# A change to a kernel

A Trainium2 kernel in Tile. Each change is traced through the code before it is run; then its result is given, and at the end why.

## The inputs

From the reference program:

~~~python
D_MODEL = 1024
BATCH = 1
SEQ = 1024
DEPTH = 1
CTX_LEN = 256
GRID_W = 64
GDN_HEADS = 4
GDN_HEAD_DIM = 128
GDN_WIDTH = GDN_HEADS * GDN_HEAD_DIM
CONV_W = 5
CHUNK = 64
ROPE_BASE = 10000.0
NA_HEADS = 8
NA_HEAD_DIM = 64
NA_WIDTH = NA_HEADS * NA_HEAD_DIM
NA_ROWS = 8
NA_COLS = 16
MIX_WIDTH = GDN_WIDTH + NA_WIDTH
IN_COLS = 4 * GDN_WIDTH + 4 * GDN_HEADS + 3 * NA_WIDTH
N_EXPERTS = 16
CAPACITY_FACTOR = 2
D_EXPERT = 1024
EPS = 1e-6
kernel_name = 'hybrid_gdn_natten_ec_dit_block'
_drawn_inputs = setup_inputs
def setup_inputs(seed: int = 0) -> dict:
    key = jax.random.key(seed)
    ks = jax.random.split(key, 20)
    f32 = jnp.float32
    nrm = lambda k, shape, s: jax.random.normal(k, shape, f32) * s
    D = D_MODEL
    dt = jnp.exp(jax.random.uniform(ks[11], (DEPTH, 2, GDN_HEADS), f32, math.log(1e-3), math.log(1e-1)))
    return {
        'x': nrm(ks[0], (BATCH, SEQ, D), 1.0),
        'c': nrm(ks[1], (BATCH, D), 1.0),
        'ctx': nrm(ks[2], (BATCH, CTX_LEN, D), 1.0),
        'c_ctx': nrm(ks[3], (D,), 1.0),
        'w_mod': nrm(ks[4], (DEPTH, D, 6 * D), 0.5 * D ** -0.5),
        'b_mod': nrm(ks[5], (DEPTH, 6 * D), 0.02),
        'norm_mix': 1.0 + nrm(ks[6], (DEPTH, D), 0.1),
        'norm_ffn': 1.0 + nrm(ks[7], (DEPTH, D), 0.1),
        'w_in': nrm(ks[8], (DEPTH, D, IN_COLS), D ** -0.5),
        'conv_qkv': nrm(ks[9], (DEPTH, CONV_W, 3 * GDN_WIDTH), CONV_W ** -0.5),
        'a_log': jnp.log(jax.random.uniform(ks[10], (DEPTH, 2, GDN_HEADS), f32, 1.0, 16.0)),
        'dt_bias': dt + jnp.log(-jnp.expm1(-dt)),
        'gdn_norm': 1.0 + nrm(ks[12], (DEPTH, GDN_HEAD_DIM), 0.1),
        'na_rpb': nrm(ks[13], (DEPTH, NA_HEADS, 2 * NA_ROWS - 1, 2 * NA_COLS - 1), 0.2),
        'w_out': nrm(ks[14], (DEPTH, MIX_WIDTH, D), MIX_WIDTH ** -0.5),
        'w_router': nrm(ks[15], (DEPTH, D, N_EXPERTS), D ** -0.5),
        'w_gate': nrm(ks[16], (DEPTH, N_EXPERTS, D, D_EXPERT), D ** -0.5),
        'w_up': nrm(ks[17], (DEPTH, N_EXPERTS, D, D_EXPERT), D ** -0.5),
        'w_down': nrm(ks[18], (DEPTH, N_EXPERTS, D_EXPERT, D), D_EXPERT ** -0.5),
        'final_norm': 1.0 + nrm(ks[19], (D,), 0.1),
    }
def setup_inputs(seed=0):
    import zlib
    import numpy as np
    out = dict(_drawn_inputs(seed))
    spreads = {}
    factors = {'ctx': 2.694,
     'b_mod': 3.59,
     'norm_ffn': 3.024,
     'a_log': 3.766,
     'gdn_norm': 4.137,
     'na_rpb': 8.0}
    for name, (base, spread) in spreads.items():
        noise = np.random.default_rng([zlib.crc32(name.encode()), seed]).standard_normal(out[name].shape)
        drawn = base * np.exp(spread * noise) if base else spread * noise
        out[name] = __import__('jax').numpy.asarray(drawn.astype(out[name].dtype))
    for name, factor in factors.items():
        out[name] = (out[name] * factor).astype(out[name].dtype)
    return out
~~~

## The kernel

This version passes the check below. Parts that the changes do not touch are left out, as marked.

~~~python
from itertools import islice
from contextlib import ExitStack, nullcontext
import concourse.bass as bass
import concourse.tile as tile
from concourse import mybir
FT = mybir.dt.float32
FR = mybir.dt.float32r
BF = mybir.dt.bfloat16
I32 = mybir.dt.int32
U32 = mybir.dt.uint32
AF = mybir.ActivationFunctionType
OP = mybir.AluOpType
AX = mybir.AxisListType
PSUM = bass.MemoryType.PSUM
DRAM = bass.MemoryType.DRAM
D = 1024
T = 1024
TC = 256
TA = T + TC
KD = 8
GH = 4
NH = 8
W = 64
NE = 16
# ... lines 25 to 27 left out
NEG = -1.0e30
def bc(ap, n):
    return ap.to_broadcast([ap.shape[0], n])
class Kern:
    def __init__(self, tc, a, out, dbg=None, upto=99):
# ... lines 33 to 37 left out
        order = [("w_gate", 0), ("w_up", 0)]
        for e in range(1, NE - 1):
            order += [("w_gate", e), ("w_down", e - 1), ("w_up", e)]
        order += [("w_gate", NE - 1), ("w_up", NE - 1), ("w_down", NE - 2), ("w_down", NE - 1)]
        self.pieces = ((*x, q) for x in order for q in range(4))
        self.raws, self.seq_no = [], 0
    def dump(self, name, ap):
        if name in self.dbg:
            self.nc.sync.dma_start(self.dbg[name], ap)
    def split(self, hi, lo, src):
        self.nc.scalar.activation(hi, src, AF.Copy)
        return self.nc.vector.tensor_tensor(lo, src, hi, op=OP.subtract)
    def weight(self, pool, src, n, tag, bufs=2):
        nc = self.nc
        w = pool.tile([128, KD, n], FT, name=tag + "f", tag=tag + "f", bufs=1)
# ... lines 53 to 60 stand in the diff
        mm(out, ah, bh, start=start, stop=False)
        mm(out, al, bh, start=False, stop=False)
        return mm(out, ah, bl, start=False, stop=stop)
    def behind(self, f):
        if self.tail is None:
            self.tail = f()
        else:
            with self.tc.issue_after(self.tail.ins):
                self.tail = f()
    def rsqrt(self, x):
        self.nc.gpsimd.tensor_tensor(x, x, self.mhalf[:x.shape[0], :x.shape[1]], op=OP.pow)
    def run(self):
# ... lines 73 to 79 left out
        self.modrow = d([4, D], FT, name="modrow")
# ... lines 81 to 83 left out
        self.yna = d([3, 128, T], FT, name="yna")
        self.kTd = d([10, 128, GH * 128], FT, name="kTd")
        self.qTd = d([8, 128, GH * 128], FT, name="qTd")
        self.knd = d([10, 128, GH * 128], FT, name="knd")
        self.vnd = d([10, 128, GH * 128], FT, name="vnd")
        self.sgd = d([GH, 128, T], FT, name="sgd")
        self.attd = d([2, 8, 128, GH * 128], FT, name="attd")
        self.Ttd = d([2, 10, 128, GH * 128], FT, name="Ttd")
        self.od = d([2, 8, 128, GH * 128], FT, name="od")
        self.x1d = d([T, D], FT, name="x1d")
        self.h2d = d([T, D + NE], FT, name="h2d")
        hpool = self.pool("hT")
        self.hp = hpool.__enter__()
        self.hTh = self.hp.tile([128, KD, TA], FR, name="hTh")
        self.hTl = self.hp.tile([128, KD, TA], FR, name="hTl")
        gwpool = self.pool("gw")
        self.gw = gwpool.__enter__()
        jpool = ExitStack()
# ... lines 102 to 110 stand in the diff
        self.groups = [w[4 * k + h] for k in (1, 0, 2) for h in range(GH)] + [
            self.a[("w_naq", "w_nak")[x[1]]][x[0]] if x[1:] else w[12 + x[0]] for _, *x in self.work]
        self.ahead = [self.weight(self.gw, self.groups.pop(0), 128, "gw")]
        self.pps = jpool.enter_context(self.pool("prps", space=PSUM, side="right"))
        self.fillers = self.filling(pj, self.pps)
        gpool, self.es_na, self.es_mo, self.es_mix = ExitStack(), ExitStack(), ExitStack(), ExitStack()
        self.gp = gpool.enter_context(self.pool("gdn", side="right"))
        self.stage_gdn_proj()
        mps.__exit__(None, None, None)
        mpool.__exit__(None, None, None)
# ... lines 121 to 128 left out
            wpool.__exit__(None, None, None)
        self.es_mo.close()
        self.es_mix.close()
        gpool.close()
        es.close()
    def consts(self):
        nc, c = self.nc, self.cons
        self.ident = c.tile([128, 128], FT, name="ident")
        nc.gpsimd.memset(self.ident, 1.0)
        nc.gpsimd.affine_select(self.ident, self.ident, pattern=[[-1, 128]], compare_op=OP.is_equal,
# ... lines 139 to 145 stand in the diff
        s4 = c.tile([128, 2, 4], FT, name="s4")
        nc.gpsimd.memset(s4, 1.0)
        nc.gpsimd.affine_select(s4, s4, pattern=[[-1, 2], [-32, 4]], compare_op=OP.is_equal, fill=0.0,
                                base=0, channel_multiplier=1)
        nc.vector.tensor_reduce(self.sel, s4, axis=AX.X, op=OP.add)
        self.osc = c.tile([128, 8, GH], FT, name="osc")
    def stage_in(self):
        tc, nc, a = self.tc, self.nc, self.a
        hh, hl = self.hTh, self.hTl
# ... lines 155 to 162 stand in the diff
            bm = p.tile([128, 6 * KD], FT, name="bm")
            nc.scalar.dma_start(bm, a["b_mod_t"])
# ... lines 165 to 197 stand in the diff
                if i < 8:
                    nc.sync.dma_start(xt, a["x"].rearrange("(r b c) d -> b r c d", r=16, b=8)[i])
                else:
                    nc.sync.dma_start(xt, a["ctx"][(i - 8) * 128:(i - 7) * 128])
                xts.append(xt)
                if i == 0:
                    for k in range(KD):
                        vf = p.tile([128, 528], FT, name="vf", bufs=2)
                        nc.sync.dma_start(vf, a["w_nav"][:, k])
                        self.split(vh[:, k], vl[:, k], vf)
            def front(i):
                xt, s = xts[i], i // 8
                sl = slice(i * 128, i * 128 + 128)
                r = p.tile([128, 1], FT, name="rs", bufs=4)
                sq = p.tile([128, D], BF, name="sq", bufs=1)
                nc.scalar.activation(sq, xt, AF.Square, accum_out=r)
                nc.vector.tensor_scalar(r, r, 1.0 / D, EPS, op0=OP.mult, op1=OP.add)
                self.rsqrt(r)
                nc.vector.tensor_scalar(xt, xt, r, None, op0=OP.mult)
                for q in range(2):
                    tp = ps.tile([128, 4, 128], FT, name="xtp", bufs=2)
                    hx = p.tile([128, 4, 128], FT, name="hx", bufs=2)
                    for j in range(4):
                        k = 4 * q + j
                        nc.tensor.transpose(tp[:, j], xt[:, k * 128:(k + 1) * 128], self.ident)
                    for j in range(4):
                        k = 4 * q + j
                        sc, sh = aff[:, 0, s, k:k + 1], aff[:, 1, s, k:k + 1]
                        if q == 0:
                            nc.scalar.activation(hx[:, j], tp[:, j], AF.Identity, scale=sc, bias=sh)
                        else:
                            nc.vector.tensor_scalar(hx[:, j], tp[:, j], sc, sh, op0=OP.mult, op1=OP.add)
                    ks = slice(4 * q, 4 * q + 4)
                    self.split(hh[:, ks, sl], hl[:, ks, sl], hx)
            def values(i):
                sl = slice(i * 128, i * 128 + 128)
                nv = p.tile([128, 512], FT, name="nv", bufs=2)
                ab = p.tile([128, 2, 8], FT, name="ab", bufs=2)
                for j in range(2):
                    acc = ps.tile([128, 512], FT, name="vproj", bufs=4)
                    js = slice(j * 264, j * 264 + 264)
                    for k in range(KD):
                        self.mm3(acc[:, :264], hh[:, k, sl], hl[:, k, sl], vh[:, k, js], vl[:, k, js], k == 0,
                                 k == KD - 1)
                    nc.scalar.activation(nv[:, j * 256:j * 256 + 256], acc[:, :256], AF.Copy)
                    nc.vector.tensor_copy(ab[:, j], acc[:, 256:264])
                nc.sync.dma_start(self.navd[i], nv)
                dst = self.abd[:T].rearrange("(r b c) d -> b r c d", r=16, b=8)[i] if i < 8 else self.abd[sl]
                nc.sync.dma_start(dst, ab.rearrange("p j d -> p (j d)"))
            front(0)
            front(1)
            for i in range(10):
# ... lines 250 to 278 stand in the diff
            wh, wl = self.weights()
            for c0, n in self.LAT + (((T, TC),) if args[1:] == [1] else ()):
                acc = ps.tile([128, 512], FT, name="proj", bufs=4)
                for k in range(KD):
                    self.behind(lambda: self.mm3(acc[:, :n], wh[:, k], wl[:, k], self.hTh[:, k, c0:c0 + n],
                                                 self.hTl[:, k, c0:c0 + n], k == 0, k == KD - 1))
                    if k == KD - 1:
                        f(p, acc, c0, n, *args)
                    yield
    def fill(self, n=1):
        for _ in range(n):
            next(self.fillers, None)
    def na_out(self, p, acc, c0, n, pr, t):
        nc = self.nc
        hi = p.tile([128, 512], FR, name="pst", bufs=3)
        lo = p.tile([128, 512], FR, name="pst", bufs=3)
        if t == 0:
            nc.scalar.activation(hi, acc, AF.Copy, scale=0.125)
            nc.vector.scalar_tensor_tensor(lo, acc, 0.125, hi, op0=OP.mult, op1=OP.subtract)
        else:
            nc.scalar.activation(hi[:, :n], acc[:, :n], AF.Copy)
            nc.vector.tensor_tensor(lo[:, :n], acc[:, :n], hi[:, :n], op=OP.subtract)
        nc.sync.dma_start(self.nqk[pr, t, 0, :, c0:c0 + n], hi[:, :n].bitcast(FT))
        nc.sync.dma_start(self.nqk[pr, t, 1, :, c0:c0 + n], lo[:, :n].bitcast(FT))
    def gate_out(self, p, acc, c0, n, h):
        nc = self.nc
        sg = p.tile([128, 512], FT, name="pst", bufs=3)
        nc.scalar.activation(sg.rearrange("p (r b c) -> p b r c", r=16, b=4), self.blk(acc), AF.Silu)
        dst = self.sgd[h].rearrange("p (r c) -> p r c", c=W)[:, :, c0 // 16:c0 // 16 + 32]
        nc.scalar.dma_start(dst, sg.rearrange("p (r c) -> p r c", c=32))
    def weights(self):
        w = self.ahead.pop(0)
        if self.groups:
            self.ahead.append(self.weight(self.gw, self.groups.pop(0), 128, "gw"))
        return w
    def project(self, ps, lens, tag, bufs):
        wh, wl = self.weights()
        outs = []
        for c0, n in lens:
            acc = ps.tile([128, 512], FT, name=tag, bufs=bufs)
            for k in range(KD):
                self.mm3(acc[:, :n], wh[:, k], wl[:, k], self.hTh[:, k, c0:c0 + n], self.hTl[:, k, c0:c0 + n],
                         k == 0, k == KD - 1)
            outs.append(acc)
        return outs
    LAT = ((0, 512), (512, 512))
    @staticmethod
    def seq(t, half):
        return t.rearrange("p (r b c) -> p b r c", r=16, b=8)[:, 4 * half:4 * half + 4]
    @staticmethod
    def blk(acc):
        return acc.rearrange("p (b r c) -> p b r c", b=4, r=16)
    def stage_gdn_proj(self):
        tc, nc, a, gp = self.tc, self.nc, self.a, self.gp
        self.ssk = gp.tile([128, 10, GH], FT, name="ssk")
        ssq = gp.tile([128, 8, GH], FT, name="ssq")
        nk = gp.tile([128, 10, GH], FT, name="nk")
        eps = gp.tile([128, 1], FT, name="eps")
        nc.gpsimd.memset(eps, EPS)
        with ExitStack() as st:
            p = st.enter_context(self.pool("gpp"))
            ps = st.enter_context(self.pool("gpps", space=PSUM))
            cw = p.tile([128, 12, 5], FT, name="cw")
            nc.sync.dma_start(cw, a["conv_t"])
            cos = p.tile([128, T], FT, name="cos")
# ... lines 344 to 425 stand in the diff
            self.dump("qT", self.qTd)
            self.dump("kT", self.kTd)
            self.dump("ssk", flat(self.ssk))
            self.dump("osc", flat(self.osc))
            self.dump("vnd", self.vnd)
            self.dump("knd", self.knd)
    def decays(self, p, ps):
        nc, a, gp = self.nc, self.a, self.gp
        ab = p.tile([128, 10, 16], FT, name="abt")
        nc.sync.dma_start(ab, self.abd.rearrange("(n p) d -> p n d", p=128))
# ... lines 436 to 440 left out
        nc.vector.tensor_tensor(z[:, 0], ab[:, :, 0:8], dtb, op=OP.add)
# ... lines 442 to 444 left out
        nc.scalar.activation(t, t, AF.Exp, scale=-1.0)
        nc.scalar.activation(t, t, AF.Ln, bias=1.0)
        nc.vector.scalar_tensor_tensor(t, z, 0.0, t, op0=OP.max, op1=OP.add)
# ... lines 448 to 450 left out
        nc.scalar.activation(lk, self.ssk, AF.Ln)
# ... lines 452 to 458 left out
        nc.gpsimd.affine_select(tri[:, 0], tri[:, 0], pattern=[[1, 128]], compare_op=OP.is_ge, fill=0.0, base=0,
                                channel_multiplier=-1)
        nc.gpsimd.affine_select(tri[:, 1], tri[:, 1], pattern=[[-1, 128]], compare_op=OP.is_ge, fill=0.0, base=0,
                                channel_multiplier=1)
        acc = ps.tile([128, 512], FT, name="A", bufs=4)
        def sums():
            for d in range(2):
                nc.tensor.matmul(acc[:, d * 40:d * 40 + 40], tri[:, d], g[:, d], start=True, stop=True)
            return nc.tensor.matmul(acc[:, 80:160], self.one, g.rearrange("p d n h -> p (d n h)"), start=True,
                                    stop=True)
        self.behind(sums)
        dec = gp.tile([128, 6, 2, 10, GH], FT, name="dec")
        gc, lb, neg, egl, kds, eg = (dec[:, i] for i in range(6))
        flat = lambda x: x.rearrange("p d n h -> p (d n h)")
        nc.vector.tensor_copy(flat(gc), acc[:, 0:80])
        lnb = t[:, 1].rearrange("p n (d h) -> p n d h", d=2)
        for d in range(2):
            nc.vector.scalar_tensor_tensor(lb[:, d], lnb[:, :, d], -1.0, lk, op0=OP.mult, op1=OP.subtract)
        nc.vector.tensor_tensor(flat(kds), acc[:, 80:160], flat(gc), op=OP.subtract)
        nc.vector.tensor_tensor(flat(kds), flat(kds), flat(lb), op=OP.add)
        nc.scalar.activation(flat(egl), acc[:, 80:160], AF.Exp)
        nc.scalar.activation(flat(kds), flat(kds), AF.Exp)
        nc.scalar.activation(flat(eg), flat(gc), AF.Exp)
        nc.vector.tensor_scalar(flat(neg), flat(eg), -1.0, None, op0=OP.mult)
        self.dec = dec
    def stage_core(self, gpool, jpool, gwpool, hpool):
        tc, nc, a = self.tc, self.nc, self.a
        with ExitStack() as ct:
# ... lines 487 to 490 left out
            self.fill(16)
# ... lines 492 to 494 left out
            for d, sg in enumerate((1, -1)):
                nc.gpsimd.affine_select(self.past[:, d], self.past[:, d], pattern=[[sg, 128]], compare_op=OP.is_ge,
                                        fill=NEG, base=0, channel_multiplier=-sg)
# ... lines 498 to 504 left out
            self.fill(6)
            for n in b0:
                for _ in self.prep(n):
                    self.fill(1)
            preps = (x for n in b1 for x in self.prep(n))
            def during0(s):
                if s % 6 != 5:
                    next(preps, None)
                self.fill(2)
            X = self.invert(b0, during0)
            for _ in preps:
                self.fill(2)
# ... lines 517 to 519 left out
            def ahead(key, src, uses=1):
                t = self.pp.tile([128, GH, 128], FT, name="_".join(map(str, key)))
                nc.sync.dma_start(t.rearrange("p h j -> p (h j)"), src)
                self.kept[key] = t, uses
            for n in (8, 9):
                ahead(("vn", n), self.vnd[n], 2)
                ahead(("kn", n), self.knd[n], 2)
            for n in (9, 8):
                ahead(("kT", n), self.kTd[n])
            self.fill(16)
            merges = self.merges(b0, X)
            next(merges)
            def during1(s):
                self.fill(next(merges, 0))
            X = self.invert(b1, during1)
            for n in merges:
                self.fill(n)
            for d, n in ((0, 8), (1, 9)):
                ahead(("Tt", d, n), self.Ttd[d, n])
            for k in self.merges(b1, X):
                self.fill(k)
# ... lines 541 to 544 left out
        self.S, parts = {}, {}
        order = ((8, 9, 0, 1, 2, 3, 4, 5, 6, 7), (9, 8, 7, 6, 5, 4, 3, 2, 1, 0))
        turns = ((0, "k"), (2, "q"), (1, "k"), (0, "y"), (2, "a"), (1, "y"), (0, "q"), (0, "s"), (1, "s"), (0, "a"))
        def scan(i, between=lambda: None, after=lambda: None):
            parts.update({d: self.scan(q, sps, d, order[d][i], i == 0, i == 9) for d in range(2)})
# ... lines 550 to 557 left out
        while next(self.fillers, 0) is None:
            scan(i, lambda: self.fill(2 if i < 1 else 1))
# ... lines 560 to 571 left out
        for j in range(i, 10):
            scan(j, after=lambda: next(some, None))
# ... lines 574 to 586 left out
        for j in range(32):
            k, fs = (j // 4 + 4) % 8, slice(j % 4 * 256, j % 4 * 256 + 256)
# ... lines 589 to 591 left out
            nc.gpsimd.tensor_tensor(self.wol[:, k, fs], wof, self.woh[:, k, fs], op=OP.subtract)
            if j % 2:
                next(blocks, None)
        for _ in blocks:
            pass
        self.dump("yna", self.yna)
        es.close()
    def prep(self, n):
        nc, p, ps = self.nc, self.p, self.ps
        lat = n < 8
        flat = lambda t: t.rearrange("p h j -> p (h j)")
        kT = self.pp.tile([128, GH, 128], FT, name="kT", bufs=2)
        nc.sync.dma_start(flat(kT), self.kTd[n])
        if lat:
            qT = self.pp.tile([128, GH, 128], FT, name="qT", bufs=2)
            nc.sync.dma_start(flat(qT), self.qTd[n])
        E = []
        for d in range(2):
            row = ps.tile([128, GH, 128], FT, name="A", bufs=4)
            self.behind(lambda: [nc.tensor.transpose(row[:, h], bc(self.dec[:, 0, d, n, h:h + 1], 128), self.ident)
                                 for h in range(GH)][-1])
            e = self.pp.tile([128, GH, 128], FT, name="E", bufs=4)
            for h in range(GH):
                g, lb = (self.dec[:, i, d, n, h:h + 1] for i in range(2))
                nc.vector.scalar_tensor_tensor(e[:, h], row[:, h], g, self.past[:, d], op0=OP.subtract, op1=OP.min)
                nc.scalar.activation(e[:, h], e[:, h], AF.Exp, bias=lb)
            E.append(e)
            yield
        kk = self.mm4(kT, kT)
        M = p.tile([128, GH, 128], FT, name="M", bufs=10)
        nc.gpsimd.tensor_tensor(M, E[0], E[1], op=OP.add)
        yield
        if lat:
            qq = self.mm4(kT, qT)
        yield
        nc.vector.tensor_tensor(M, M, kk, op=OP.mult)
        self.U[n] = M
        if lat:
# ... lines 630 to 632 left out
            yield
    def mm4(self, lhs, rhs):
        o = self.ps.tile([128, GH, 128], FT, name="A", bufs=4)
        self.behind(lambda: [self.nc.tensor.matmul(o[:, h], lhs[:, h], rhs[:, h], start=True, stop=True)
                             for h in range(GH)][-1])
        return o
    def invert(self, chunks, during):
        nc, p = self.nc, self.p
        blk = lambda name: p.tile([128, 32, 32], FT, name=name, tag="inv", bufs=9)
        Dg = blk("Dg")
        nc.gpsimd.memset(Dg, 0.0)
        for ci, n in enumerate(chunks):
            M = self.U[n]
            for b in range(4):
                r = slice(32 * b, 32 * b + 32)
                nc.vector.tensor_copy(Dg[r, 4 * ci:4 * ci + 4], M[r, :, r])
        L = blk("Lb")
        nc.vector.transpose(L.rearrange("p i j -> p (i j)"), Dg.rearrange("p u i -> p i u"))
        X = [blk(f"X{d}") for d in range(2)]
# ... lines 652 to 654 left out
        for s in range(31):
            for d in range(2):
                if d == 0:
                    j, rows, cols = s, slice(s + 1, 32), slice(0, s + 1)
                else:
                    j, rows, cols = 31 - s, slice(0, 31 - s), slice(31 - s, 32)
# ... lines 661 to 664 left out
                eng.tensor_tensor(tv, L[:, rows, j:j + 1].to_broadcast([128, nr, ncol]),
                                        X[d][:, j:j + 1, cols].to_broadcast([128, nr, ncol]), op=OP.mult)
                eng.tensor_tensor(X[d][:, rows, cols], X[d][:, rows, cols], tv, op=OP.subtract)
            during(s)
        out = {}
        for d in range(2):
            xn, xt = blk(f"XN{d}"), blk(f"XT{d}")
            nc.vector.transpose(xn.rearrange("p u c -> p c u"), X[d].rearrange("p i c -> p c i"))
            nc.vector.transpose(xt.rearrange("p u i -> p i u"), X[d])
            out["N", d], out["T", d] = xn, xt
        return out
    def merges(self, chunks, X):
# ... lines 677 to 679 left out
        B = [slice(32 * b, 32 * b + 32) for b in range(4)]
        t = [{} for _ in chunks]
        def neg(dst, src):
            nc.scalar.activation(dst, src, AF.Copy, scale=-1.0)
        def negv(dst, src):
            nc.vector.tensor_scalar(dst, src, -1.0, None, op0=OP.mult)
        def first(i):
            us = slice(4 * i, 4 * i + 4)
            Tt = t[i]["T"] = self.Ts[2 * (self.Tsi % 2):2 * (self.Tsi % 2) + 2]
            self.Tsi += 1
            for b, r in enumerate(B):
                copy(P1[r, :, r], X["N", b % 2][r, us])
                nc.scalar.activation(Q1[r, :, r], X["T", 1 - b % 2][r, us], AF.Copy)
            for b, r in enumerate(B):
                for d in range(2):
                    nc.gpsimd.tensor_scalar(Tt[d][r, :, r], X["T", d][r, us], 1.0, 0.0, op0=OP.mult, op1=OP.add)
        def left(i, key, P):
            v = mm4(self.U[chunks[i]], P)
            V = t[i][key] = p.tile([128, GH, 128], FT, name="V", bufs=2)
            nc.scalar.activation(V, v, AF.Copy)
# ... lines 700 to 702 left out
        def second(i):
            us = slice(4 * i, 4 * i + 4)
            w, wt, Tt = t[i]["w"], t[i]["wt"], t[i]["T"]
# ... lines 706 to 709 left out
            for b, r in enumerate(B):
                nc.scalar.activation(Q2[r, :, r], X["T", 1 - b // 2][r, us], AF.Copy)
# ... lines 712 to 717 left out
        def done(i):
            wt, Tt = mm4(t[i]["V2"], Q2), t[i]["T"]
# ... lines 720 to 724 left out
        yield 4
        left(0, "V1", P1)
        yield 1
        right(0)
        second(0)
        for i in range(len(chunks)):
# ... lines 731 to 734 left out
            yield 1
            left(i, "V2", P2)
            yield 1
            if more:
                right(i + 1)
                yield 1
# ... lines 741 to 743 left out
            yield 1
    def na_blocks(self):
        nc, p = self.nc, self.np
        nav = p.tile([128, 10, 512], FT, name="nav")
        def load(pr):
            later = lambda: self.tc.issue_after(self.last_od) if self.last_od else nullcontext()
            bias = p.tile([128, 2560], FT, name="bias", bufs=2)
            with later():
                nc.gpsimd.dma_start(bias, self.a["na_bias"][pr])
            Q, KK = [], []
            ops.append((Q, KK, bias))
            for i in range(2):
                yield
                with later():
                    me = slice(i * 64, i * 64 + 64)
# ... lines 759 to 761 left out
                    for t in range(2):
                        x = p.tile([128, T], FR, name=f"Q{t}{i}", bufs=2)
                        nc.gpsimd.dma_start(x, self.nqk[pr, 0, t, me, 0:T].unsqueeze(0).to_broadcast([2, 64, T]))
                        Q.append(x)
            hs = slice(pr * 128, pr * 128 + 128)
            with later():
                nc.gpsimd.dma_start(nav[:, :, hs], self.navd[:, :, hs].rearrange("n p d -> p n d"))
        lag, turned, ops = [], [], []
        yield from load(0)
        yield
        for _ in range(4):
            yield
        for pr in range(4):
            yT = (self.yt if pr % 2 else p).tile([128, T], FT, name="yT")
            for b in range(8):
# ... lines 777 to 781 left out
                if b == (2 if pr else 4) and pr < 3:
                    for _ in load(pr + 1):
                        pass
                yield
        for x in lag:
            turned.append(self.na_turn(p, self.nps, *x))
            self.na_values(p, self.nps, nav, *turned.pop(0))
            yield
        self.na_values(p, self.nps, nav, *turned.pop(0))
        yield
    @staticmethod
    def na_span(b):
        lo, hi = max(b - 1, 0), min(b + 1, 7)
        return lo, hi - lo + 1
    def na_scores(self, p, ps, b, Q, KK, bias):
        nc = self.nc
        lo, nb = self.na_span(b)
        n = 128 * nb
        qs = slice(128 * b, 128 * b + 128)
        bo = 0 if nb == 3 else (1024 if b == 0 else 1792)
        sm = p.tile([128, 2, 2], FT, name="sm", bufs=8)
        S = ps.tile([128, 1536], FT, name="S", bufs=1)
        P = []
        def products():
            for i in range(2):
                lat = S[:, 512 - n:512] if i == 0 else S[:, 1024:1024 + n]
                con = S[:, 512:768] if i == 0 else S[:, 768:1024]
                for out, kap in ((lat, KK[i][:, 128 * lo:128 * lo + n]), (con, KK[i][:, T:])):
                    nc.tensor.matmul(out, Q[2 * i][:, qs], kap, start=True, stop=False)
                    r = nc.tensor.matmul(out, Q[2 * i + 1][:, qs], kap, start=False, stop=True)
            return r
        self.behind(products)
        for i in range(2):
            pt = p.tile([128, 640], FT, name="P", bufs=8)
            s0, b0 = (512 - n, bo) if i == 0 else (768, bo + n)
            nc.vector.tensor_tensor_reduce(pt[:, :n + TC], S[:, s0:s0 + n + TC], bias[:, b0:b0 + n + TC], 1.0, NEG,
# ... lines 818 to 820 left out
        for i in range(2):
            nc.scalar.activation(P[i][:, :n + TC], P[i][:, :n + TC], AF.Exp, bias=sm[:, i, 0:1],
                                 accum_out=sm[:, i, 1:2])
# ... lines 824 to 827 left out
    def na_turn(self, p, ps, pr, b, yT, P):
        nc = self.nc
        lo, nb = self.na_span(b)
        nch = nb + 2
        PT = [p.tile([128, 640], FT, name="PT", bufs=4) for i in range(2)]
        chunks = [(i, j) for i in range(2) for j in range(nch)]
        for c0 in range(0, 2 * nch, 4):
            part = chunks[c0:c0 + 4]
            tp = ps.tile([128, 4, 128], FT, name="tp", bufs=self.tpb)
            self.behind(lambda: [nc.tensor.transpose(tp[:, g], P[i][:, j * 128:(j + 1) * 128], self.ident)
                                 for g, (i, j) in enumerate(part)][-1])
            for i in range(2):
                js = [(g, j) for g, (h, j) in enumerate(part) if h == i]
                if js:
                    (g0, j0), m = js[0], len(js)
                    dst = PT[i][:, j0 * 128:(j0 + m) * 128]
                    nc.scalar.activation(dst, tp[:, g0:g0 + m].rearrange("p g t -> p (g t)"), AF.Copy)
        return pr, b, yT, PT
    def na_values(self, p, ps, nav, pr, b, yT, PT):
        nc = self.nc
        lo, nb = self.na_span(b)
        nch = nb + 2
        y = ps.tile([128, 4, 128], FT, name="tp", bufs=self.tpb)[:, 0]
        def products():
            for i in range(2):
                h = 2 * pr + i
                for j in range(nch):
                    kb = j if i == 0 else (j - 2) % nch
                    vb = lo + kb if kb < nb else 8 + kb - nb
                    r = nc.tensor.matmul(y[i * 64:i * 64 + 64], nav[:, vb, h * 64:h * 64 + 64],
                                         PT[i][:, j * 128:(j + 1) * 128], start=j == 0, stop=j == nch - 1,
                                         tile_position=(0, i * 64))
            return r
# ... lines 861 to 869 left out
        S = self.S.get(d)
# ... lines 871 to 943 left out
        nc.scalar.activation(sq, x, AF.Square, accum_out=r)
# ... lines 945 to 947 left out
    def stage_mix_out(self):
# ... lines 949 to 955 left out
        rows = lambda t, r: t[r:r + NE]
        groups = (0, 1), (2, 3), (4, 5), (6,), (7,)
        def place(n, at):
            g, t = next((g, x.index(n)) for g, x in enumerate(groups) if n in x)
            for h in range(2):
                nc.scalar.activation(rows(cand[g % 2], 64 * t + 32 * h), at[:, 64 * h:64 * h + 64], AF.Copy,
                                     scale=1.0 if (n > 0) == (h > 0) else -1.0)
# ... lines 963 to 971 left out
        def ranked_halves(g, nt):
            r = 64 * nt - 16
            src, dst = cand[g % 2][0:r], done[g % 2][0:r]
# ... lines 975 to 981 left out
        def ranked_tiles(g, nt):
            dst = done[g % 2]
# ... lines 984 to 993 left out
        with ExitStack() as st:
            p = st.enter_context(self.pool("mop"))
            ps = st.enter_context(self.pool("mops", space=PSUM))
            wh, wl = self.woh, self.wol
# ... lines 998 to 1004 left out
                o = p.tile([128, 2, GH, 128], FT, name="of", bufs=2)
# ... lines 1006 to 1029 left out
            def gated(n):
                yh, yl, ov, sg = ys[n]
                tp = ps.tile([128, GH, 128], FT, name="otp", bufs=1)
# ... lines 1033 to 1036 left out
            def projected(n, f, j0, j1):
                yh, yl = ys[n][:2]
                if j0 == 0:
                    yos[n, f] = ps.tile([128, 512], FT, name="yo", bufs=4)
                fs = slice(f * 512, f * 512 + 512)
                self.behind(lambda: [self.mm3(yos[n, f], yh[:, k], yl[:, k], wh[:, k, fs], wl[:, k, fs], k == 4, k == 3)
                                     for k in KS[j0:j1]][-1])
# ... lines 1044 to 1067 left out
            def transposed(n, f):
                if f == 0:
                    hTs[n] = p.tile([128, KD, 128], FT, name="h2T")
                tp = ps.tile([128, 4, 128], FT, name="htp", bufs=2)
# ... lines 1072 to 1112 left out
            def columns(x, fn):
                for q in range(2):
                    tp = ps.tile([128, 4, 128], FT, name="htp", bufs=2)
# ... lines 1116 to 1194 left out
    def top(self):
        tc, nc, tk = self.tc, self.nc, self.tk
        C, L = self.best
        with self.pool("tops", space=PSUM) as ps:
# ... lines 1199 to 1223 left out
            def prefix(o, x):
                nc.tensor.matmul(o, tri, x, start=True, stop=False)
                for j in range(7):
                    src = x[:, j * NE:j * NE + NE].rearrange("p (o e) -> p o e", o=1).to_broadcast([128, 7 - j, NE])
# ... lines 1228 to 1238 left out
    def raw(self):
# ... lines 1240 to 1249 left out
    def stage_moe(self):
        tc, nc, a, tk = self.tc, self.nc, self.a, self.tk
        NS = 5
        with ExitStack() as st:
# ... lines 1254 to 1256 left out
            idx, xs = {}, {}
            self.used = 0
            def piece(name, e, q, parts=1):
# ... lines 1260 to 1265 left out
                hl = [[p.tile([128, D], FR, name=x, bufs=NS) for x in ("wh", "wl")] for j in range(2)]
                for c, j in ((c, j) for c in range(parts) for j in range(2)):
                    cs = slice(c * D // parts, (c + 1) * D // parts)
# ... lines 1269 to 1275 left out
            def transposed(x):
                xh = p.tile([128, KD, 128], FR, name="xh", bufs=3)
                xl = p.tile([128, KD, 128], FR, name="xl", bufs=3)
                for q in range(2):
                    tp = ps.tile([128, 4, 128], FT, name="tp", bufs=2)
# ... lines 1281 to 1304 left out
                o = ps.tile([128, 4, 128], FT, name="tp", bufs=2)
# ... lines 1306 to 1356 left out
            fn = p.tile([128, D], FT, name="fn")
# ... lines 1358 to 1365 left out
            yh = p.tile([128, D], FR, name="wh", bufs=NS)
            yl = p.tile([128, D], FR, name="wl", bufs=NS)
# ... lines 1368 to 1394 left out
                    o = [ps.tile([128, 4, 128], FT, name="tp", bufs=2).rearrange("p k t -> p (k t)") for f in range(2)]
# ... lines 1396 to 1420 left out
def na_bias(rpb):
# ... lines 1422 to 1427 left out
    for b, c0, n in ((1, 0, 24), (0, 0, 16), (7, 48, 16)):
        q = 8 * b + np.arange(8)
        k = (c0 + np.arange(n)).reshape(-1, 1, 8)
        cs = np.clip(q - 8, 0, 48)[:, None, None, None]
# ... lines 1432 to 1439 left out
def rope_tables():
# ... lines 1441 to 1445 left out
    sin = np.concatenate([-np.sin(ang[0]), np.sin(ang[0]), -np.sin(ang[1]), np.sin(ang[1])], 1)
# ... lines 1447 to 1495 left out
~~~

## The check

Each version is built for the chip and then run in the instruction-level simulator with its race detector on. The run must end, and the outputs must be finite and agree with the reference within bounds. A version can fail by a data race, a semaphore race, a deadlock, NaN or inf, wrong values, a read of memory that it has not written, or a refusal by the build. The simulator fills memory that was never written with NaN and refuses most reads of bytes that still belong to an earlier tile. Tile gives a tile its slot at its first write; tiles of one tag take their slots in the order in which the code first writes them, while other ready work may be reordered; a deadlock over slots is found when the kernel is built.

## Change 1, to the kernel above

~~~diff
--- before.py
+++ after.py
@@ -53,8 +53,7 @@
         nc.sync.dma_start(w, src)
         hi = pool.tile([128, KD, n], FR, name=tag + "h", tag=tag + "h", bufs=bufs)
         lo = pool.tile([128, KD, n], FR, name=tag + "l", tag=tag + "l", bufs=bufs)
-        nc.scalar.activation(hi, w, AF.Copy)
-        nc.gpsimd.tensor_tensor(lo, w, hi, op=OP.subtract)
+        self.split(hi, lo, w)
         return hi, lo
     def mm3(self, out, ah, al, bh, bl, start=True, stop=True):
         mm = self.nc.tensor.matmul
@@ -102,9 +101,11 @@
         pj = jpool.enter_context(self.pool("prj"))
         mpool = self.pool("mrp")
         self.mp = mpool.__enter__()
+        self.st32 = self.mp.tile([128, KD, 32], FT, name="st32")
+        nc.gpsimd.memset(self.st32, 0.0)
+        self.stage_in()
         mps = self.pool("mrps", space=PSUM)
         self.mps = mps.__enter__()
-        self.stage_in()
         w = self.a["w_gdn"]
         attn = [(self.na_out, pr, t) for pr in range(4) for t in range(2)]
         self.work = attn[:6] + [(self.gate_out, h) for h in range(GH)] + attn[6:]
@@ -139,7 +140,6 @@
                                 fill=0.0, base=0, channel_multiplier=1)
         self.mhalf = c.tile([128, 32], FT, name="mhalf")
         nc.gpsimd.memset(self.mhalf, -0.5)
-        self.cs = c.tile([128, KD], FT, name="cs")
         self.one = c.tile([128, 128], FT, name="one")
         nc.gpsimd.memset(self.one, 1.0)
         self.sel = c.tile([128, 2], FT, name="sel")
@@ -155,8 +155,6 @@
         with ExitStack() as st:
             p = st.enter_context(self.pool("modp"))
             ps = st.enter_context(self.pool("modps", space=PSUM))
-            st32 = p.tile([128, KD, 32], FT, name="st32")
-            nc.gpsimd.memset(st32, 0.0)
             cc = p.tile([128, 2, KD], FT, name="cc")
             nc.scalar.dma_start(cc[:, 0], a["c_t"])
             nc.scalar.dma_start(cc[:, 1], a["cc_t"])
@@ -165,33 +163,20 @@
             nm = p.tile([128, KD], FT, name="nm")
             nc.scalar.dma_start(nm, a["norm_mix_t"])
             for i in range(2):
-                nc.scalar.activation(st32[:, :, i], cc[:, i], AF.Silu)
-            nc.vector.tensor_copy(self.cs, st32[:, :, 0])
+                nc.scalar.activation(self.st32[:, :, i], cc[:, i], AF.Silu)
             aff = p.tile([128, 2, 2, KD], FT, name="aff")
             msd = ps.tile([128, 2, KD, 2], FT, name="msd")
-            for half in range(2):
-                ks = slice(4 * half, 4 * half + 4)
-                for seg in (1, 0):
-                    c0 = seg * D + half * 512
-                    acc = self.mps.tile([128, 512], FT, name="macc", bufs=1)
-                    for kk in range(2):
-                        w = self.mp.tile([128, 4, 512], FT, name="wmr", bufs=3)
-                        nc.sync.dma_start(w, a["w_mod"][kk * 512:kk * 512 + 512, c0:c0 + 512].rearrange(
-                            "(k p) n -> p k n", p=128))
-                        for g in range(4):
-                            nc.tensor.matmul(acc[32 * g:32 * g + 32], st32[:, 4 * kk + g], w[:, g],
-                                             start=kk == 0, stop=kk == 1, tile_position=(0, 32 * g))
-                    m = p.tile([128, 512], FT, name="nv", bufs=2)
-                    nc.scalar.activation(m, acc, AF.Copy)
+            for seg in (1, 0):
+                m = self.modulation(p, ps, "vproj", 4, seg)
+                for half in range(2):
+                    r = slice(64 * half, 64 * half + 64)
                     for j in range(4):
-                        nc.tensor.matmul(msd[:, seg, 4 * half + j], m[:, j * 128:(j + 1) * 128], self.sel, start=True,
-                                         stop=True)
-                for i in range(2):
-                    nc.vector.tensor_tensor(aff[:, 0, i, ks], msd[:, 1, ks, i], bm[:, KD + 4 * half:KD + 4 * half + 4],
-                                            op=OP.add)
-                    nc.vector.scalar_tensor_tensor(aff[:, 0, i, ks], aff[:, 0, i, ks], 1.0, nm[:, ks], op0=OP.add,
-                                                   op1=OP.mult)
-                    nc.vector.tensor_tensor(aff[:, 1, i, ks], msd[:, 0, ks, i], bm[:, ks], op=OP.add)
+                        nc.tensor.matmul(msd[:, seg, 4 * half + j], m[r, j * 128:(j + 1) * 128], self.sel[r],
+                                         start=True, stop=True)
+            for i in range(2):
+                nc.vector.tensor_tensor(aff[:, 0, i], msd[:, 1, :, i], bm[:, KD:2 * KD], op=OP.add)
+                nc.vector.scalar_tensor_tensor(aff[:, 0, i], aff[:, 0, i], 1.0, nm, op0=OP.add, op1=OP.mult)
+                nc.vector.tensor_tensor(aff[:, 1, i], msd[:, 0, :, i], bm[:, 0:KD], op=OP.add)
             xts, vl, vh = [], p.tile([128, KD, 528], FR, name="vl"), p.tile([128, KD, 528], FR, name="vh")
             for i in range(10):
                 xt = p.tile([128, D], FT, name="xt", bufs=5)
@@ -250,29 +235,40 @@
                 if i < 8:
                     front(i + 2)
                 values(i)
-                if i in (4, 6, 8):
-                    self.mod_row(i // 2 - 2)
-    def mod_row(self, j):
-        nc, p = self.nc, self.mp
-        c0 = 2 * D + j * 512
-        t = p.tile([1, 512], FT, name="mrt", bufs=2)
-        nc.sync.dma_start(t, self.a["b_mod"][:, c0:c0 + 512])
-        acc = p.tile([128, 512], FT, name="mac", bufs=1)
-        for kk in range(2):
-            w = p.tile([128, 4, 512], FT, name="wmr", bufs=3)
-            nc.sync.dma_start(w, self.a["w_mod"][kk * 512:kk * 512 + 512, c0:c0 + 512].rearrange(
+    def modulation(self, p, ps, tag, bufs, seg):
+        nc = self.nc
+        acc = [ps.tile([128, 512], FT, name=tag, bufs=bufs) for half in range(2)]
+        for kk in range(4):
+            w = self.mp.tile([128, 2, D], FT, name="wmr", bufs=3)
+            (nc.sync if seg < 2 else nc.gpsimd).dma_start(w, self.a["w_mod"][kk * 256:kk * 256 + 256, seg * D:seg * D + D].rearrange(
                 "(k p) n -> p k n", p=128))
-            for g in range(4):
-                k = 4 * kk + g
-                if k == 0:
-                    nc.vector.tensor_scalar(acc, w[:, g], self.cs[:, k:k + 1], None, op0=OP.mult)
-                else:
-                    nc.vector.scalar_tensor_tensor(acc, w[:, g], self.cs[:, k:k + 1], acc, op0=OP.mult, op1=OP.add)
-        r = self.mps.tile([128, 512], FT, name="macc", bufs=1)
-        nc.tensor.matmul(r[0:1], self.one[:, 0:1], acc, start=True, stop=True)
-        nc.vector.tensor_tensor(t, r[0:1], t, op=OP.add)
-        seg, o = divmod(c0 - 2 * D, D)
-        nc.sync.dma_start(self.modrow[seg:seg + 1, o:o + 512], t)
+            def products():
+                for half in range(2):
+                    for g in range(2):
+                        c = 64 * half + 32 * g
+                        r = nc.tensor.matmul(acc[half][c:c + 32], self.st32[:, 2 * kk + g],
+                                             w[:, g, 512 * half:512 * half + 512], start=kk == 0, stop=kk == 3,
+                                             tile_position=(0, c))
+                return r
+            self.behind(products)
+        m = p.tile([128, 512], FT, name="nv", bufs=2)
+        for half in range(2):
+            r = slice(64 * half, 64 * half + 64)
+            nc.scalar.activation(m[r], acc[half][r], AF.Copy)
+        return m
+    def mod_rows(self, p, seg):
+        nc = self.nc
+        t = p.tile([1, 2, 512], FT, name="mrt", bufs=1)
+        nc.sync.dma_start(t, self.a["b_mod"][:, seg * D:seg * D + D])
+        m = self.modulation(p, self.mps, "macc", 2, seg)
+        yield
+        for half in range(2):
+            k = slice(64 * half, 64 * half + 64)
+            r = self.mps.tile([128, 512], FT, name="macc", bufs=2)
+            self.behind(lambda: nc.tensor.matmul(r[0:1], self.sel[k, 0:1], m[k], start=True, stop=True))
+            nc.vector.tensor_tensor(t[:, half], r[0:1], t[:, half], op=OP.add)
+        nc.sync.dma_start(self.modrow[seg - 2:seg - 1], t.rearrange("p h n -> p (h n)"))
+        yield
     def filling(self, p, ps):
         nc = self.nc
         for f, *args in self.work:
@@ -344,82 +340,91 @@
             sin = p.tile([128, T], FT, name="sin")
             nc.sync.dma_start(cos, a["rope_cos"])
             nc.sync.dma_start(sin, a["rope_sin"])
-            def conv(dst, raw, gi, n):
-                nc.scalar.activation(dst, raw[:, 0:n], AF.Copy, scale=cw[:, gi, 0:1])
-                for j in range(1, 5):
-                    nc.vector.scalar_tensor_tensor(dst, raw[:, j:j + n], cw[:, gi, j:j + 1], dst, op0=OP.mult,
-                                                   op1=OP.add)
-                nc.scalar.activation(dst, dst, AF.Silu)
-            def natural(x, n0, n, fn):
-                for g in range(0, n, 4):
-                    m = min(4, n - g)
-                    tp = ps.tile([128, 4, 128], FT, name="gtp", bufs=2)
-                    for j in range(m):
-                        nc.tensor.transpose(tp[:, j], x[:, (g + j) * 128:(g + j + 1) * 128], self.ident)
-                    fn(tp, n0 + g, m)
-            def head(kind, h, wait=0):
+            raws = {n: [p.tile([128, n + 4], FT, name=f"raw{n}{j}") for j in range(2)] for n in (T, TC)}
+            for n in raws:
+                for x in raws[n]:
+                    nc.gpsimd.memset(x[:, 0:2], 0.0)
+                    nc.gpsimd.memset(x[:, n + 2:n + 4], 0.0)
+            flat = lambda t: t.rearrange("p n h -> p (n h)")
+            streams = (0, T), (T, TC)
+            order = [(kind, h) for kind in (1, 0, 2) for h in range(GH)]
+            xs = {}
+            def projected(t):
+                kind, h = order[t]
+                wh, wl = self.weights()
+                for c0, n in self.LAT + (((T, TC),) if kind else ()):
+                    acc = self.pps.tile([128, 512], FT, name="proj", bufs=4)
+                    self.behind(lambda: [self.mm3(acc[:, :n], wh[:, k], wl[:, k], self.hTh[:, k, c0:c0 + n],
+                                                  self.hTl[:, k, c0:c0 + n], k == 0, k == KD - 1)
+                                         for k in range(KD)][-1])
+                    if c0 < T:
+                        nc.scalar.activation(self.seq(raws[T][t % 2][:, 2:2 + T], c0 // 512), self.blk(acc), AF.Copy)
+                    else:
+                        nc.scalar.activation(raws[TC][t % 2][:, 2:2 + TC], acc[:, :n], AF.Copy)
+                    yield
+            def convolved(t):
+                kind, h = order[t]
                 gi = 4 * kind + h
-                outs = self.project(self.pps, self.LAT if kind == 0 else self.LAT + ((T, TC),), "proj", 4)
-                self.fill(wait)
-                for c0, n, accs in ((0, T, outs[:2]), (T, TC, outs[2:])):
-                    if not accs:
+                for c0, n in streams[:1 + (kind > 0)]:
+                    raw = raws[n][t % 2]
+                    x = xs[t, n] = p.tile([128, n], FT, name=f"xs{n}", bufs=3)
+                    nc.scalar.activation(x, raw[:, 0:n], AF.Copy, scale=cw[:, gi, 0:1])
+                    for j in range(1, 5):
+                        nc.vector.scalar_tensor_tensor(x, raw[:, j:j + n], cw[:, gi, j:j + 1], x, op0=OP.mult,
+                                                       op1=OP.add)
+                    nc.scalar.activation(x, x, AF.Silu)
+                    if kind == 2:
                         continue
-                    raw = p.tile([128, n + 4], FT, name=f"raw{n}", bufs=2)
-                    nc.gpsimd.memset(raw[:, 0:2], 0.0)
-                    nc.gpsimd.memset(raw[:, n + 2:n + 4], 0.0)
                     if n == T:
-                        for half in range(2):
-                            nc.scalar.activation(self.seq(raw[:, 2:2 + n], half), self.blk(accs[half]), AF.Copy)
-                    else:
-                        nc.scalar.activation(raw[:, 2:2 + n], accs[0][:, :n], AF.Copy)
-                    if kind < 2:
-                        x = p.tile([128, n], FT, name=f"xs{n}", bufs=2)
-                    else:
-                        x = p.tile([128, n], FT, name=f"cv{n}", bufs=1)
-                    conv(x, raw, gi, n)
-                    if kind < 2 and n == T:
                         sw = p.tile([128, T], FT, name="sw", bufs=2)
                         for q in range(4):
                             nc.sync.dma_start(sw[32 * q:32 * q + 32], x[32 * (q ^ 1):32 * (q ^ 1) + 32])
-                        nc.gpsimd.tensor_tensor(sw, sw, sin, op=OP.mult)
                         nc.vector.tensor_tensor(x, x, cos, op=OP.mult)
+                        nc.vector.tensor_tensor(sw, sw, sin, op=OP.mult)
                         nc.vector.tensor_tensor(x, x, sw, op=OP.add)
+                    dst = (self.qTd if kind == 0 else self.kTd)[c0 // 128:(c0 + n) // 128]
+                    nc.sync.dma_start(dst[:, :, h * 128:h * 128 + 128].rearrange("n p t -> p n t"),
+                                      x.rearrange("p (n t) -> p n t", t=128))
+            def natural(t):
+                kind, h = order[t]
+                hs = slice(h * 128, h * 128 + 128)
+                for c0, n in ((0, 512), (512, 512), (T, TC))[:3 if kind else 2]:
+                    x, o = (xs[t, T], c0) if c0 < T else (xs[t, TC], 0)
+                    n0, m = c0 // 128, n // 128
+                    tp = ps.tile([128, 4, 128], FT, name="gtp", bufs=2)
+                    self.behind(lambda: [nc.tensor.transpose(tp[:, j], x[:, o + j * 128:o + (j + 1) * 128], self.ident)
+                                         for j in range(m)][-1])
+                    src = tp
+                    if kind:
+                        src = p.tile([128, 4, 128], FT, name="kst", bufs=3)
+                        if kind == 1:
+                            nc.scalar.activation(src[:, :m], tp[:, :m], AF.Copy)
+                        else:
+                            for j in range(m):
+                                nc.scalar.activation(src[:, j], tp[:, j], AF.Copy, scale=nk[:, n0 + j, h:h + 1])
+                        dst = (None, self.knd, self.vnd)[kind][n0:n0 + m]
+                        nc.sync.dma_start(dst[:, :, hs].rearrange("n p d -> p n d"), src[:, :m])
                     if kind < 2:
-                        dst = (self.qTd if kind == 0 else self.kTd)[c0 // 128:(c0 + n) // 128]
-                        nc.sync.dma_start(dst[:, :, h * 128:h * 128 + 128].rearrange("n p t -> p n t"),
-                                          x.rearrange("p (n t) -> p n t", t=128))
-                    def keys(tp, n0, m):
-                        kn = p.tile([128, 4, 128], FT, name="kst", bufs=3)
-                        nc.scalar.activation(kn[:, :m], tp[:, :m], AF.Copy)
-                        nc.sync.dma_start(self.knd[n0:n0 + m, :, h * 128:h * 128 + 128].rearrange("n p d -> p n d"),
-                                          kn[:, :m])
-                        norms(kn, n0, m, self.ssk)
-                    def norms(tp, n0, m, ss):
                         for j in range(m):
                             jk = p.tile([128, 128], FT, name="junk", bufs=2)
-                            nc.scalar.activation(jk, tp[:, j], AF.Square, accum_out=ss[:, n0 + j, h:h + 1])
-                    def values(tp, n0, m):
-                        vn = p.tile([128, 4, 128], FT, name="kst", bufs=3)
-                        for j in range(m):
-                            nc.scalar.activation(vn[:, j], tp[:, j], AF.Copy, scale=nk[:, n0 + j, h:h + 1])
-                        nc.sync.dma_start(self.vnd[n0:n0 + m, :, h * 128:h * 128 + 128].rearrange("n p d -> p n d"),
-                                          vn[:, :m])
-                    fn = (lambda tp, n0, m: norms(tp, n0, m, ssq), keys, values)[kind]
-                    natural(x, c0 // 128, n // 128, fn)
-            for h in range(GH):
-                head(1, h)
-                if h in (1, 3):
-                    self.mod_row(3 + h // 2)
-            flat = lambda t: t.rearrange("p n h -> p (n h)")
-            nc.scalar.activation(flat(nk), flat(self.ssk), AF.Sqrt, bias=eps)
-            for h in range(GH):
-                head(0, h)
-                if h == 1:
-                    self.mod_row(5)
-            for h in range(GH):
-                head(2, h, 12 if h == 3 else 0)
-                if h < 2:
-                    self.mod_row(6 + h)
+                            nc.scalar.activation(jk, src[:, j], AF.Square,
+                                                 accum_out=(ssq, self.ssk)[kind][:, n0 + j, h:h + 1])
+                    yield
+            late, rows = iter(()), iter(())
+            for t in range(len(order) + 2):
+                if t == 2 + GH:
+                    nc.scalar.activation(flat(nk), flat(self.ssk), AF.Sqrt, bias=eps)
+                if t in (1, 3, 5, 7):
+                    rows = self.mod_rows(p, 2 + t // 2)
+                if t > 1:
+                    late = natural(t - 2)
+                for _ in projected(t) if t < len(order) else (self.fill(5) for j in range(3)):
+                    next(late, None)
+                    next(rows, None)
+                for _ in late:
+                    pass
+                if t < len(order):
+                    convolved(t)
             nc.vector.tensor_scalar(flat(self.osc), flat(ssq), 128.0, 128.0 * EPS, op0=OP.mult, op1=OP.add)
             self.rsqrt(flat(self.osc))
             nc.vector.tensor_scalar(flat(self.ssk), flat(self.ssk), EPS, None, op0=OP.add)
~~~

### Trace

1. Hunks in order.
- `weight`: `lo` now comes from `split`, a VectorE subtract in place of GpSimd.
- `run`: `st32` moves to pool `mrp`; the PSUM pool `mrps` opens after `stage_in`.
- `consts`: `self.cs` is dropped.
- `stage_in`: the modulation uses `modulation(p, ps, "vproj", 4, seg)`; `msd` is filled by K=64 matmuls from `m[r]` and `self.sel[r]`; `aff` is done over all 8 k at once.
- `mod_row` is replaced by `modulation` and `mod_rows`: tags `wmr` [128,2,1024], `macc` bufs=2, `nv`, `mrt` [1,2,512].
- `stage_gdn_proj`: fixed `raws`, generators `projected` and `natural`, a plain function `convolved`, `xs` bufs=3, a pipelined loop over t = 0..13.

2. `split` in `weight`. VectorE writes an FR `lo` from FT `w` and FR `hi`, all in SBUF from partition 0. `front` and the `vh`/`vl` loads use this form with the same dtypes, so the operands are legal on that engine. `self.cs` had readers only in the removed `mod_row`.

3. `modulation` indices. `w[p,g,n] = w_mod[kk*256+g*128+p, seg*D+n]`, so chunk k = 2kk+g, matching `st32[:, 2*kk+g]`. Output `acc[half][c:c+32]` with c = 0, 32 for half 0 and c = 64, 96 for half 1. Each quadrant has one group: start at kk=0, stop at kk=3. The Trainium skill, "PSUM — Partial Sum Buffer", states that groups in different quadrants of one bank are independent. `m[r]` reads exactly the written partitions: 0..63 of `acc[0]`, 64..127 of `acc[1]`. `st32` is zeroed first, columns 0 and 1 written by Silu. `sel[p,i]` is 1 where p = i+32j, so `sel[0:64]` picks rows i and 32+i, and `sel[64:128]` picks 64+i and 96+i. The sum covers even and odd k. Values agree: `msd[:, seg, 4*half+j]` holds columns half*512+j*128.

4. The `msd` matmuls. `msd` is [128,2,8,2] fp32, 128 bytes per partition, one PSUM tile, one bank. The line is `nc.tensor.matmul(msd[:, seg, 4 * half + j], m[r, j*128:(j+1)*128], self.sel[r], start=True, stop=True)`. For seg=1:
- half 0, j=0..3: operands start at partition 0, K=64, row tile 0, columns 16..23 of the bank.
- half 1, j=0..3: operands start at partition 64, K=64, row tile 64, columns 24..31 of the same bank.
M=128, so every write covers all four quadrants. Before the change both operands spanned 128 partitions, a single row tile. The Trainium skill, "TensorE: Matmul & The Clock Gate", says the row tile position follows the operands' start partition and that small-K matmuls in distinct row groups run concurrently.

5. Does anything separate half 0's j=3 from half 1's j=0? The two write disjoint columns of one bank of one tile, and for two TensorE instructions Tile adds no wait. Half 1 waits on the ScalarE copy into `m[64:128]`; half 0 waits on the copy into `m[0:64]`. Neither wait names a matmul of half 0. These matmuls are not inside `behind`, and `behind` gives only an issue-order edge. Between two TensorE instructions Tile relies on queue order, which orders starts and ends but lets row tiles overlap. The PSUM page cited in step 3 states that different row tiles may not access one bank at the same time, that software must synchronise them, and that two such writes into one bank and quadrant raise the collision or give wrong sums. The same pair repeats for seg=0. Finding: two unsynchronised row-tile writes into the `msd` bank, early in `stage_in`.

6. `mod_rows`. Here `r` is a fresh `macc` tile per half, row tile 0 then row tile 64. Slots: `acc[0]`, `acc[1]` take both; `r` half 0 takes a slot released after a ScalarE copy, `r` half 1 the other or the same after the VectorE add. Two live tiles have separate banks, so this row-tile pair is safe. `r[0:1]` is written before the add reads it. The DMA into `t` [1,2,512] from a [1,1024] source moves 1024 elements; whether the builder accepts this pair of shapes is left open here. `seg` = 2,3,4,5 at t = 1,3,5,7, stored to `modrow[0..3]`. Each `projected` at those t yields 3, 3, 2, 2 times, and `mod_rows` needs two `next` calls, the store being traced before the second yield. All four rows are written.

7. PSUM banks. `stage_in`: `msd` 1, `xtp` 2, `vproj` 4 = 7, with `mrps` not yet open. `stage_gdn_proj`: `macc` 2, `proj` 4, `gtp` 2 = 8, the limit. `vproj` with bufs=4 holds two tiles per seg, released after the copies.

8. The loop by hand. t=0: `projected(0)` fills `raws[*][0]`, then `convolved(0)`. t=1: buffer 1. t=2: `projected(2)` overwrites buffer 0 after `convolved(0)` was traced, a tracked write-after-read; `natural(0)` runs between. `convolved(2)` allocates the third `xs1024` when t=0's readers are all traced, so at most 3 are live against bufs=3. The margin columns 0:2 and n+2:n+4 are zeroed once and never overwritten. `ssk` is complete after `natural(3)` at t=5, drained by `for _ in late`; the Sqrt at t=6 follows. `nk` is first read in `natural(8)` at t=10. For kind 0, `natural` skips `xs[t, TC]`, which `convolved` never makes. t=12, 13 call `fill(5)` three times and drain `natural(10)`, `natural(11)`. Weight order (1,0,2) matches `self.groups`.

9. `behind` chains. Products waiting on `wmr` or `macc` slots wait for earlier traced matmuls and copies, so the chain follows trace order and shows no cycle. The `wmr` loads for seg ≥ 2 go on GpSimd's queue, fp32 to fp32, a plain copy.

10. SBUF growth: `xs1024` +4 KiB, `xs256` +1 KiB, `nv` in `gpp` +4 KiB, `st32` +1 KiB; removed `cv1024` 4 KiB, `cv256` 1 KiB, `mac` 2 KiB. Growth is small and the total cannot be formed.

11. Weighing. The values, slots and bank counts close. The first fault is step 5: K=64 matmuls from partitions 0 and 64 write one `msd` bank with no semaphore between them, present on every schedule and met in `stage_in` before any later stage. A refusal for space or for the `mrt` DMA shape is possible but unsupported by printed lines. The forecast is a PSUM bank conflict reported as a data race.

Verdict before the run: it fails with a data race (chance of passing: 22 in 100).

### Result

The version failed with a data race.

~~~text
PsumBankConflict: PSUM bank conflict (core 0): PE WRITE(msd_120) and the earlier PE WRITE(msd_120) both use PSUM bank 0, partitions 0-31, and nothing orders them: the earlier instruction is PE instruction #28 and engine PE is only synchronized with PE instructions through #24. PSUM collision: two Tensor Engine matmuls from different row tiles (stationary operands at SBUF partitions 0 and 64, tiling mode 64x128) write the same PSUM bank quadrant (partitions 0-127 and 0-127) without ordering. The PE array runs different row tiles of one tiling mode concurrently; on trn2 this is NRT error 1004 (PSUM_COLLISION) at 4 or more fp32 columns per matmul and silently wrong sums at 1-2 columns.
Prior Instruction I-153 :  PE Matmult out=[dt.float32@msd_120_set+22:[[32, 128], [1, 2]]] in=[dt.float32@sel_67_set:[[2, 64], [1, 2]], dt.float32@nv_147_set+384:[[512, 64], [1, 128]]] start_tensor_calc=True stop_tensor_calc=True tile_size=(64, 128) tile_position=(0, 0) 
Current Instruction I-154 :  PE Matmult wait:S[Activation_49]>=7 out=[dt.float32@msd_120_set+24:[[32, 128], [1, 2]]] in=[dt.float32@sel_67_set+128:[[2, 64], [1, 2]], dt.float32@nv_147_set+32768:[[512, 64], [1, 128]]] start_tensor_calc=True stop_tensor_calc=True tile_size=(64, 128) tile_position=(64, 0) 
~~~

## Trying a fix

Step 5 found this fault. I-153 writes msd_120 from partition 0, and I-154 writes it from partition 64, waiting only for the ScalarE copy of m. Giving each half its own msd tile keeps every bank to one row tile; mod_rows already separates its halves.

~~~diff
--- before.py
+++ after.py
@@ -166,5 +166,5 @@
                 nc.scalar.activation(self.st32[:, :, i], cc[:, i], AF.Silu)
             aff = p.tile([128, 2, 2, KD], FT, name="aff")
-            msd = ps.tile([128, 2, KD, 2], FT, name="msd")
+            msd = [ps.tile([128, 2, 4, 2], FT, name="msd", bufs=2) for half in range(2)]
             for seg in (1, 0):
                 m = self.modulation(p, ps, "vproj", 4, seg)
@@ -172,10 +172,14 @@
                     r = slice(64 * half, 64 * half + 64)
                     for j in range(4):
-                        nc.tensor.matmul(msd[:, seg, 4 * half + j], m[r, j * 128:(j + 1) * 128], self.sel[r],
+                        nc.tensor.matmul(msd[half][:, seg, j], m[r, j * 128:(j + 1) * 128], self.sel[r],
                                          start=True, stop=True)
-            for i in range(2):
-                nc.vector.tensor_tensor(aff[:, 0, i], msd[:, 1, :, i], bm[:, KD:2 * KD], op=OP.add)
-                nc.vector.scalar_tensor_tensor(aff[:, 0, i], aff[:, 0, i], 1.0, nm, op0=OP.add, op1=OP.mult)
-                nc.vector.tensor_tensor(aff[:, 1, i], msd[:, 0, :, i], bm[:, 0:KD], op=OP.add)
+            for half in range(2):
+                ks = slice(4 * half, 4 * half + 4)
+                for i in range(2):
+                    nc.vector.tensor_tensor(aff[:, 0, i, ks], msd[half][:, 1, :, i],
+                                            bm[:, KD + 4 * half:KD + 4 * half + 4], op=OP.add)
+                    nc.vector.scalar_tensor_tensor(aff[:, 0, i, ks], aff[:, 0, i, ks], 1.0, nm[:, ks], op0=OP.add,
+                                                   op1=OP.mult)
+                    nc.vector.tensor_tensor(aff[:, 1, i, ks], msd[half][:, 0, :, i], bm[:, ks], op=OP.add)
             xts, vl, vh = [], p.tile([128, KD, 528], FR, name="vl"), p.tile([128, KD, 528], FR, name="vh")
             for i in range(10):
~~~

Each msd tile now has its own bank and takes matmuls from one row tile for both segs. The PSUM count in stage_in becomes msd 2, xtp 2, vproj 4, which is 8, the limit, with mrps not yet open. The affine reads cover the same columns with the same bias and norm slices. The failing version reached the simulator, so its SBUF total and the mrt DMA passed the build. A later fault in stage_gdn_proj that the early stop hid remains the main risk. Chance of passing: 80 in 100.

The patched version passed the check.

The pass confirms that the row-tile conflict is gone and that no later fault was hidden behind it; the patched version was not run on a chip. The patch cures the fault without ordering the two halves, so the K=64 matmuls may still overlap. It gives up the last free PSUM bank of `stage_in` and the `aff` steps over all 8 k at once. A K=128 matmul with a zero-masked `sel` would also do.

## Why change 1 failed

The rule comes from the Trainium skill, "PSUM — Partial Sum Buffer": different row tiles may not use one bank at once, and software must synchronise them. Before the change the `msd` matmuls had 128-partition operands, a single row tile, so queue order sufficed.

A chip could be harmed: at 2 columns per matmul, page and message both give silently wrong sums where the writes overlap (not run on a chip).

The trace in hindsight. Steps 4 and 5 decided it and predicted the reported pair: half 0's j=3 against half 1's j=0, with the later one waiting on ScalarE only. The failing version built and reached the simulator, which settles two open doubts: the build accepts the `mrt` DMA of step 6, from a [1,1024] source, and the SBUF total that step 10 could not form fits. The patched version leaves `mod_rows` untouched and passes, which bears out step 6 on its two row tiles.

To carry over. When a change slices matmul operands to K<128 at different start partitions, check whether outputs from different row tiles land in one PSUM bank over the same quadrants with no synchronisation between them. Queue order on TensorE does not separate different row tiles of one tiling mode, even at disjoint columns.
